# A change to a kernel

A Trainium2 kernel in raw Bass. Each change is traced through the code before it is run; then its result is given, and at the end why.

## The inputs

From the reference program:

~~~python
D_MODEL = 1024
BATCH = 1
SEQ = 512
DEPTH = 1
CHUNK = 64
EPS = 1e-6
MLA_HEADS = 8
MLA_Q_RANK = 384
MLA_KV_RANK = 256
MLA_NOPE = 64
MLA_ROPE = 32
MLA_V = 64
MLA_QK = MLA_NOPE + MLA_ROPE
ROPE_THETA = 10000.0
Q_BLOCK = 128
RWKV_HEADS = 8
RWKV_HEAD = 64
RWKV_DIM = RWKV_HEADS * RWKV_HEAD
W_LORA = 64
A_LORA = 64
G_LORA = 128
LN_X_EPS = 64e-5
MIX_WIDTH = MLA_HEADS * MLA_V + RWKV_DIM
MLA_COLS = MLA_Q_RANK + MLA_KV_RANK + MLA_ROPE
RWKV_COLS = 3 * RWKV_DIM + W_LORA + A_LORA + G_LORA
IN_COLS = MLA_COLS + RWKV_COLS
MLA_SPLITS = (MLA_Q_RANK, MLA_Q_RANK + MLA_KV_RANK)
RWKV_SPLITS = (RWKV_DIM, 2 * RWKV_DIM, 3 * RWKV_DIM, 3 * RWKV_DIM + W_LORA, 3 * RWKV_DIM + W_LORA + A_LORA)
PEER_HEADS = 8
N_KEYS = 128
N_EXPERTS = N_KEYS * N_KEYS
PEER_DQ = 256
PEER_DHALF = PEER_DQ // 2
PEER_TOPK = 16
TOK_BLOCK = 128
CONV_CH = D_MODEL // 2
CONV_K = 31
CONV_GROUPS = 8
POOL_CH = D_MODEL // 2
POOL_WINDOWS = (2, 4, 8, 16)
N_POOL_GROUPS = len(POOL_WINDOWS)
FFN_K = 3
def setup_inputs(seed=0):
    out = dict(first_inputs(seed))
    for name, value in second_inputs(seed + 1).items():
        if name != "x":
            out[name + "_2"] = value
    return out
def setup_inputs(seed=0):
    import zlib
    import numpy as np
    out = dict(_drawn_inputs(seed))
    spreads = {}
    factors = {'g_cq': 2.83,
     'g_qnorm': 2.874,
     'g_knorm': 3.053,
     'g_attn_out': 9.706,
     'w2': 2.963,
     'a0': 2.846,
     'ln_x_w': 14.013,
     'ln_x_b': 13.756,
     'g_ffn': 8.037,
     'b_ada_2': 8.0,
     'b_dw_a_2': 8.0,
     'ln_a_g_2': 200.0,
     'ln_a_b_2': 200.0,
     'pool_scale_2': 164.107,
     'ln1_b_2': 2.854,
     'b_dw_f_2': 27.502,
     'ln2_b_2': 2.831}
    for name, (base, spread) in spreads.items():
        noise = np.random.default_rng([zlib.crc32(name.encode()), seed]).standard_normal(out[name].shape)
        drawn = base * np.exp(spread * noise) if base else spread * noise
        out[name] = __import__('jax').numpy.asarray(drawn.astype(out[name].dtype))
    for name, factor in factors.items():
        out[name] = (out[name] * factor).astype(out[name].dtype)
    return out
~~~

## The kernel

This version passes the check below. Parts that the changes do not touch are left out, as marked.

~~~python
from contextlib import ExitStack
import numpy as np
import concourse.bass as bass
from concourse import mybir
ALU = mybir.AluOpType
ACT = mybir.ActivationFunctionType
F32 = mybir.dt.float32
I32 = mybir.dt.int32
U32 = mybir.dt.uint32
AX = mybir.AxisListType.X
P = 128
S = 512
NT = S // P
D = 1024
KD = D // P
EPS = 1e-6
LN_EPS = 1e-5
H = 8
DQK = 96
DN = 64
DR = 32
HALF = DR // 2
QR = 384
KVR = 256
MLA_COLS = QR + KVR + DR
RD = 512
RM = RD // P
LN_X_EPS = 64e-5
KAPPA = float(np.exp(-0.5))
LEVELS = 7
NK = 128
TOPK = 16
NSEL = H * TOPK
RING = 8
SEVEN = 28
def ring_slot(turn):
    return turn % 7 if turn < SEVEN else (turn - SEVEN) % RING
def ring_before(turn):
    if turn == SEVEN + 7:
        return None
    before = turn - (7 if turn < SEVEN + 7 else RING)
    return before if before >= 0 else None
def ring_uses(turn):
    before = ring_before(turn)
    return 1 if before is None else 1 + ring_uses(before)
CONV_K = 31
SHARED = 10
POOL = (2, 4, 8, 16)
D_FF = 2816
NF = D_FF // P
ALPHA = 2.0 ** 0.25
DIAG_AT, ROWS_AT = 0, 17
ADD_AT, BACK_AT, NORM_AT, TURN_AT, EXP_AT = 1, 3, (7, 10, 13), 15, 119
STEPS = 32
PARTS = 4
HEADS = H // PARTS
PSEL = NSEL // PARTS
PART_STEPS = 19
PART_AT = [None] + [2 + 20 * i for i in range(PARTS - 1)]
PART_EXP, PART_GATES = 15, 22
LAG = 2
MIX_FROM = 14
MIX_NORM_AT = {2: (29, 31, 34, 36), 3: (39, 41, 44, 46)}
MIX_TURN_AT = {2: 39, 3: 49}
QUERY_FROM, QUERY_TO = 53, 114
def select_at(t):
    return [62 + 7 * i // 4 for i in range(STEPS)] if t == 1 else [15 + 3 * i for i in range(STEPS)]
GATES_AT = 124
HALF_FROM, GATED_TO, MUL_AT, CONV_FROM = 20, 47, 53, 57
EARLY = 26
def half_steps(t, k):
    if t < 3 or k < HALF_FROM:
        return range(0)
    if k < GATED_TO:
        at = [64 * (k + i - HALF_FROM) // (GATED_TO - HALF_FROM) for i in (0, 1)]
    else:
        at = [64 + (8 * EARLY - 64) * (k + i - GATED_TO) // (P - GATED_TO) for i in (0, 1)]
    return range(*at)
def conv_steps(t, k):
    if t < 3 or k < CONV_FROM:
        return range(0)
    return range(3 * (k - CONV_FROM) // 2, 3 * (k + 1 - CONV_FROM) // 2)
CH = 4096
NWR = 3
JOBS = [
    ("hT", 4, 4), ("pm", 4, 4), ("cT", 3, 2), ("q", 4, 4), ("kv", 4, 4), ("qkT", 14, 8),
    ("att", 38, 64), ("pr", 2, 0), ("ada0", 1, 0), ("lora", 12, 0), ("ada1", 19, 0), ("kn", 0, 5), ("bonus", 0, 1),
    ("tok", 0, 4),
    ("inv", 8, 4), ("tok2", 4, 4), ("invz", 24, 44), ("chain", 17, 28),
    ("wo0", 0, 2), ("x0", 1, 1), ("pq0", 16, 0), ("s0", 4, 0), ("yT", 1, 1), ("wo", 0, 2),
    ("yT2", 2, 2), ("xT", 1, 1), ("pq", 16, 0), ("s", 4, 0), ("wo2", 8, 0), ("pq2", 16, 0), ("s2", 8, 0), ("acc", 46, 10), ("in2", 24, 4), ("ln", 0, 2), ("yb", 0, 8),
    ("pw", 0, 8), ("wout", 3, 13), ("up", 44, 0), ("down", 4, 4), ("end", 0, 0),
]
FIRST_A, FIRST_D = {}, {}
_a = _d = 0
for _name, _na, _nd in JOBS:
    FIRST_A[_name], FIRST_D[_name] = _a, _d
    _a, _d = _a + _na, _d + _nd
PR_EARLY, PR_IN_ATT = 6, 12
def pr_after(u):
    m = PR_EARLY + (u - 2) // 3
    return m if (u - 2) % 3 == 0 and PR_EARLY <= m < PR_IN_ATT else None
def unit_job(u):
    return FIRST_A["att"] + u + sum(pr_after(v) is not None for v in range(u))
def pr_job(m):
    if m < PR_EARLY:
        return FIRST_A["qkT"] + m
    return FIRST_A["att"] + 4 * (m - PR_EARLY) + 3 if m < PR_IN_ATT else FIRST_A["pr"] + m - PR_IN_ATT
def chain_a(c):
    return FIRST_A["chain"] + 3 * c + (0, 2, 4, 5)[c]
def ada_job(i):
    if i >= 10:
        return chain_a(i - 10) + 3
    return FIRST_A["ada1"] + 2 * (i - 1) if i > 0 else FIRST_A["ada0"]
SCORE_AT = 117
def last_steps(k):
    return range(min(4 * k, 4 * KD), min(4 * k + 4, 4 * KD))
FIRST_SCORE_AT = 11
def mix_steps(k):
    if k < MIX_FROM:
        return range(0)
    return range(min(3 * (k - MIX_FROM) // 2, 4 * KD), min(3 * (k + 1 - MIX_FROM) // 2, 4 * KD))
def query_steps(k):
    if k < QUERY_FROM:
        return range(0)
    at = [P * (k + i - QUERY_FROM) // (QUERY_TO - QUERY_FROM) for i in (0, 1)]
    return range(min(at[0], P), min(at[1], P))
PQ_SECOND = [12, 13, 14, 15, 0, 1, 2, 3, 4, 5, 6, 7, 8, 9, 10, 11]
def half_job(b):
    return FIRST_A["acc"] + 16 + b + (2 if b >= EARLY else 0)
def back_job(t):
    return FIRST_A["acc"] + (0, 4, 8, 16 + EARLY)[t]
PQ_THIRD = [8, 9, 10, 11, 4, 5, 6, 7, 12, 13, 14, 15, 0, 1, 2, 3]
def _cols(items):
    at, n = {}, 0
    for name, w in items:
        at[name] = (n, n + w)
        n += w
    return at, n
CONST, NCONST = _cols([("ident", P), ("ones", P), ("sel", P), ("lowrow", P), ("negrow", P),
                       ("level", LEVELS * P), ("strict", P), ("incl", P), ("heads", P), ("head2", 2),
                       ("invfreq", HALF), ("iota", TOPK), ("cnt", 4 * 16)])
VECS = [("g_mix", 8), ("mu", 14), ("g_cq", 3), ("g_ckv", 2), ("w0", 4), ("a0", 4), ("k_k", 4), ("k_a", 4),
        ("r_k", 4), ("c", 8), ("b_mod", 32), ("w_conv", 4 * CONV_K), ("b_conv", 4), ("ln_a_g", 4),
        ("ln_a_b", 4), ("pool_scale", 8), ("w_ff", 44 * 3), ("b_ff", 44)]
VEC, NVEC = _cols(VECS)
ROW1, NROW1 = _cols([("g_q", DQK), ("g_k", DQK), ("g_attn", RD), ("ln_x_w", RD), ("ln_x_b", RD)])
ROW2, NROW2 = _cols([("b_g1", D), ("b_g2", D), ("ln1_g", D), ("ln1_b", D), ("ln2_g", D), ("ln2_b", D)])
def constants():
    c = np.zeros((P, NCONST), np.float32)
    def put(name, v):
        a, b = CONST[name]
        c[:, a:b] = v
    i, j = np.arange(P)[:, None], np.arange(P)[None, :]
    put("ident", i == j)
    put("ones", 1.0)
    put("sel", (i % 32 == 0) & (j == 0))
    lev = [((j & (1 << l)) > 0) & ((i & (1 << l)) == 0) & ((i >> (l + 1)) == (j >> (l + 1)))
# ... lines 159 to 173 left out
def build(nc, x, pos, cst, vec, row1, gffn, row2, w_in, w_uq, w_uk, w_uv, lora, w_o, w_pq, keys, uv,
          w_ada, w_in2, w_pw, w_pool, w_out, w_up, w_down, out):
    with ExitStack() as ctx:
        def sb(name, shape, dt=F32):
            return ctx.enter_context(nc.sbuf_tensor(name, shape, dt))
        X = sb("X", [P, NT, D])
        HN = sb("HN", [P, NT, D])
        HT = sb("HT", [P, KD, S])
        WR = sb("WR", [P, NWR, CH])
        AR = sb("AR", [P, 22784])
        C = sb("C", [P, NCONST])
        V = sb("V", [P, NVEC])
        RW = sb("RW", [P, 2048])
        SC = sb("SC", [P, 1288])
        PA = ctx.enter_context(nc.psum_tensor("PA", [P, 4, 512], F32))
        PD = ctx.enter_context(nc.psum_tensor("PD", [P, 4, 512], F32))
        def cc(name):
            return C[:, CONST[name][0]:CONST[name][1]]
        def vv(name, m=None):
            a, b = VEC[name]
            return V[:, a:b] if m is None else V[:, a + m:a + m + 1]
        def r1(name):
            return RW[:, ROW1[name][0]:ROW1[name][1]]
        def ar(a, n, *dims):
            v = AR[:, a:a + n]
            if len(dims) == 1:
                return v.rearrange("p (a b) -> p a b", a=dims[0])
            if len(dims) == 2:
                return v.rearrange("p (a b c) -> p a b c", a=dims[0], b=dims[1])
            return v
        ident = cc("ident")
        LV = cc("level").rearrange("p (l n) -> p l n", n=64)
# ... lines 206 to 217 left out
        for nm in names:
            s[nm] = ctx.enter_context(nc.semaphore(nm))
        w_sem = [ctx.enter_context(nc.semaphore(f"w_slot{i}")) for i in range(NWR + 6)]
        uv_full = [ctx.enter_context(nc.semaphore(f"uv_full{i}")) for i in range(RING)]
        n = {nm: 0 for nm in names}
        def tell(ins, name):
            n[name] += 1
            ins.then_inc(s[name], 1)
        QK = ar(0, 6144).rearrange("p (t g d) -> p t g d", t=NT, g=2 * H)
        QKT = ar(6144, 8192, 2 * H)
        VA = ar(14336, 2048, NT)
        CT = ar(16384, 2560, 5)
        PM = ar(18944, 2688, NT)
        PB = ar(18944, 1024, 2)
        PT = ar(19968, 1024, 2)
        RT, KT, VT, LT = (ar(2048 * i, 2048, 4) for i in range(4))
        SG, CS, AT, KK, GT, E1, E2 = (ar(2048 * i, 2048, 4) for i in range(4, 11))
        RAW = ar(16384, 4 * 513, 4)
        RAWX = ar(20992, 3 * 513, 3)
        def raw_rows(m):
            return RAW[:, m % 7, :] if m % 7 < 4 else RAWX[:, m % 7 - 4, :]
        VTOK = HT[:, 0:4, :]
        KTOK, BTOK = SG, CS
        MT, CTL, XI, ZI = VT, LT, E1, E2
        XP = HT[:, 4:8, :]
        XTS = WR[:, 0, :].rearrange("p (q c n) -> p q c n", q=4, n=P)
        UR64 = HN[0:64, :, 512:1024]
        BY_HALF = [0, 2, 4, 6, 1, 3, 5, 7]
        def XT(h):
            a = 512 * BY_HALF.index(h)
            return WR[:, 0, a:a + 512]
        MATS = [ar(4096, 3072).rearrange("p (m h n) -> p m h n", m=3, h=H),
                ar(18432, 3072).rearrange("p (m h n) -> p m h n", m=3, h=H)]
        FS = [ar(4096 + 3072, 1024, 2), ar(18432 + 3072, 1024, 2)]
        UV = AR[:, 0:RING * 2048].rearrange("p (r n) -> p r n", r=RING)
        QPT0 = ar(18432, 2048, 16)
        QPT = [ar(18432, 2048, 16), WR[:, 2, 2048:4096].rearrange("p (m n) -> p m n", m=16), ar(18432, 2048, 16)]
        ADAROW = [HN[:, i % 2 if i < 10 else 2, 512:1024] for i in range(12)]
        SS = [ar(20480, 2048), None, ar(20480, 2048), RW]
        def score(t, g):
            return HT[:, g // 2, P * (g % 2):P * (g % 2) + P] if t == 1 else SS[t][:, P * g:P * g + P]
        CAND = ar(16384, 2048)
        GF = C[:, CONST["lowrow"][0]:CONST["lowrow"][0] + D]
        ROWDIAG = CAND
# ... lines 262 to 266 left out
        def y0(k):
            return HT[:, 4 + k // 2, P + P * (k % 2):2 * P + P * (k % 2)]
        def y0_half(i):
            return HT[:, 4 + 2 * i:6 + 2 * i, P:3 * P].rearrange("p a (b n) -> p a b n", b=2)
        def x0(k):
            return HT[:, 4 + k, 3 * P:4 * P] if k < 4 else HT[:, k, 0:P]
        SGA = ar(0, 2048, 4)
        PO = ar(0, 2048, 4)
        YAP = ar(2048, 4 * 542, 4)
        UP = ar(4216, 4 * 528, 4)
        CV = ar(6328, 2048, 4)
        GA = ar(8376, 4096, 8)
        GB = ar(12472, 4096, 8)
        R2 = ar(16600, NROW2)
        MG = HT
        EQ = VT
        FT = ar(0, NF * S, NF)
        HT4 = ar(11264, 4096, 8)
        UR = HN.rearrange("p a b -> p (a b)")[:, 0:4 * 514].rearrange("p (a b) -> p a b", a=4)
        UC = HT[:, 0:4, :]
        sc_at = [0]
        def small(w, dt=F32):
            a = sc_at[0]
            sc_at[0] += w
            assert sc_at[0] <= 1288, sc_at[0]
            v = SC[:, a:a + w]
            return v if dt is F32 else v.bitcast(dt)
# ... lines 294 to 316 left out
        GATE = lvl[:, 1024:1280].rearrange("p (r n) -> p r n", r=2)
        IDX = lvl[:, 768:1024].rearrange("p (r n) -> p r n", r=2).bitcast(U32)
        UP1 = [lvl[:, 0:768].rearrange("p (a b) -> p a b", a=2), SC[:, t_end:t_end + 768].rearrange("p (a b) -> p a b", a=2)]
        DOT = small(RING)
        GEL = small(RING)
        csil2 = small(8)
        STATE = [tmid, HN[:, NT - 1, 512:1024]]
        ffst = small(14 * NT)
        chunks = []
        HOME = [WR[:, i, :] for i in range(NWR)] + [ar(4096 * i, 4096) for i in range(3)] + [ar(14336, 2048), WR[:, 2, 2048:4096], WR[:, 2, 0:2048]]
        SLOTS = []
        def col_chunk(w, c0, w_cols, chan, job, k=KD):
            chunks.append((k * w_cols, w[:, c0:c0 + w_cols].rearrange("(k p) n -> p k n", p=P), k, chan, job))
# ... lines 330 to 368 left out
        EARLIER = [[j for j in range(i) if SLOTS[j] == SLOTS[i]] for i in range(len(chunks))]
        s_down = ctx.enter_context(nc.semaphore("down_chunk"))
        CNUM = {}
# ... lines 372 to 378 left out
        def chunk(pe, number, k=None):
            cols, _, kk, _, _ = chunks[number]
            pe.wait_ge(w_sem[SLOTS[number]], 16 * (len(EARLIER[number]) + 1))
            return HOME[SLOTS[number]][:, 0:cols].rearrange("p (k n) -> p k n", k=k or kk)
# ... lines 383 to 428 left out
        def _(pe):
            cnt = {"a": 0, "d": 0}
            def bank(chan):
                j = cnt[chan]
                cnt[chan] += 1
                if j >= 4:
                    pe.wait_ge(s[chan + "_free"], j - 3)
                return (PA if chan == "a" else PD)[:, j % 4, :]
            def full(chan, ins):
                ins.then_inc(s[chan + "_full"], 1)
            def transposes(chan, srcs, rows=P, cols=P):
                b = bank(chan)
                for i, src in enumerate(srcs):
                    ins = nc.tensor.transpose(b[0:cols, rows * i:rows * i + rows], src, ident[0:rows, 0:rows])
                full(chan, ins)
            def product(chan, pairs, w=512, rows=P):
                b = bank(chan)[0:rows, 0:w]
                for i, (lhsT, rhs) in enumerate(pairs):
                    ins = nc.tensor.matmul(b, lhsT, rhs, start=(i == 0), stop=(i == len(pairs) - 1))
                full(chan, ins)
            def turn_block(ready, t, chans):
                pe.wait_ge(s[ready], t + 1)
                for i in range(2):
                    transposes(chans[i], [HN[:, t, P * k:P * k + P] for k in range(4 * i, 4 * i + 4)])
            def turn(ready, count=1):
                for k in range(KD):
                    if k == 0:
                        pe.wait_ge(s[ready], NT * count)
                    transposes("ad"[k % 2], [HN[:, t, P * k:P * k + P] for t in range(NT)])
# ... lines 458 to 480 left out
            def projection(m):
                w = chunk(pe, CNUM["pr"] + m // 4)
                product("a", [(w[:, k, P * (m % 4):P * (m % 4) + P], HT[:, k, :]) for k in range(KD)])
# ... lines 484 to 512 left out
            def modulation_rows(i):
                w = chunk(pe, CNUM["ada"] + i)
                b = bank("a")
                for k in range(KD):
                    o = 32 * (k % 4)
                    ins = nc.tensor.matmul(b[o:o + 32, :], csil2[:, k:k + 1].broadcast_to([P, 32]), w[:, k, :],
                                           start=(k < 4), stop=(k >= 4))
                full("a", ins)
            def modulation_columns(i):
                pe.wait_ge(s["a_free"], ada_job(i) + 1)
                b = bank("a")
                for m in range(4):
                    ins = nc.tensor.matmul(b[:, m:m + 1], ADAROW[i][:, P * m:P * m + P], cc("sel")[:, 0:1],
                                           start=True, stop=True)
                full("a", ins)
            def modulation(first, last):
                for i in range(first, last):
                    modulation_rows(i)
                    if 0 < i < 10:
                        modulation_columns(i - 1)
# ... lines 533 to 579 left out
            def half_blocks(chan, pairs, upper=False):
                b = bank(chan)
                for i in range(8):
                    for o in ((0,) if upper else (0, 64)):
                        lhsT, rhs, at = pairs(i, o)
                        ins = nc.tensor.matmul(b[at:at + 64, 64 * i:64 * i + 64], lhsT, rhs, start=True, stop=True)
                full(chan, ins)
            def token_block(z, q, i, o):
                h = BY_HALF[2 * q + i // 4]
                hd, tok = 64 * (h % 2), P * (i % 4) + o
                return z[hd:hd + 64, h // 2, tok:tok + 64]
            def block(z, q, i, o):
                return z[o:o + 64, q, 64 * i:64 * i + 64]
# ... lines 593 to 623 left out
            def matrices(c):
                sl = slice(P * c, P * c + P)
                for left, right in ((KT, KK), (KT, RT), (AT, RT)):
                    both = [bank("d"), bank("d")]
                    for q in range(4):
                        for odd in range(2):
                            o = 64 * odd
                            ins = nc.tensor.matmul(both[odd][:, P * q:P * q + P], left[o:o + 64, q, sl],
                                                   right[o:o + 64, q, sl], start=True, stop=True)
                            if q == 3:
                                full("d", ins)
            def in_halves(b, hv, pairs):
                for i, (lhsT, rhs) in enumerate(pairs):
                    for o in (0, 64):
                        ins = nc.tensor.matmul(b[o:o + 64, hv], lhsT[:, o:o + 64], rhs, start=(i == 0),
                                               stop=(i == len(pairs) - 1))
                return ins
# ... lines 641 to 695 left out
            def scores(q, g4):
                b = bank("a")
                for i in range(4):
                    g = 4 * g4 + i
                    ins = nc.tensor.matmul(b[:, P * i:P * i + P], q[:, g, :], kw[:, g, :], start=True, stop=True)
                full("a", ins)
# ... lines 702 to 718 left out
            def mix_step(c):
                t, half, k = 2 + c // (2 * KD), c // KD % 2, c % KD
                if k == 0:
                    b_mix[0] = bank("a")
                ins = nc.tensor.matmul(b_mix[0], HT[:, k, P * t:P * t + P], w_mix[half][:, k, :],
                                       start=(k == 0), stop=(k == KD - 1))
                if k == KD - 1:
                    full("a", ins)
            b_pq = [None]
            def first_query_step(j, k):
                m = PQ_SECOND[j]
                wq = chunk(pe, CNUM["pq"] + m // 4)
                if k == 0:
                    b_pq[0] = bank("a")
                ins = nc.tensor.matmul(b_pq[0][:, 0:P], wq[:, k, P * (m % 4):P * (m % 4) + P], HT[:, k, P:2 * P],
                                       start=(k == 0), stop=(k == KD - 1))
                if k == KD - 1:
                    full("a", ins)
            def query_step(c):
                m, k = PQ_THIRD[c // KD], c % KD
                wq = chunk(pe, (CNUM["pq0"], CNUM["pq1"], CNUM["pq"] + 2, CNUM["pq3"])[m // 4])
                if c == 0:
                    pe.wait_ge(s["a_free"], FIRST_A["pq2"])
                if k == 0:
                    b_pq[0] = bank("a")
                ins = nc.tensor.matmul(b_pq[0][:, 0:2 * P], wq[:, k, P * (m % 4):P * (m % 4) + P], HT[:, k, 2 * P:S],
                                       start=(k == 0), stop=(k == KD - 1))
                if k == KD - 1:
                    full("a", ins)
            b_half = [None]
            def half_step(c):
                m, k = c // KD, c % KD
                w = chunk(pe, CNUM["in2a"] + m // 4)
                if c == 0:
                    pe.wait_ge(s["a_free"], half_job(0))
                if k == 0:
                    b_half[0] = bank("a")
                ins = nc.tensor.matmul(b_half[0][:, 0:3 * P], w[:, k, P * (m % 4):P * (m % 4) + P], HT[:, k, 0:3 * P],
                                       start=(k == 0), stop=(k == KD - 1))
                if k == KD - 1:
                    full("a", ins)
            for j in range(12):
                for k in range(KD):
                    first_query_step(j, k)
            for t in range(NT):
                acc = [bank("d"), bank("d")]
                for k in range(NSEL):
                    if k == BACK_AT and t > 0:
                        turn_block("sum_out", t - 1, "aa")
                    for i in (2, 3):
                        if t == 0 and k == MIX_TURN_AT[i]:
                            turn_block("xn2", i, "aa")
                    if k == TURN_AT and t > 0:
                        turn_block("xn3", t - 1, "aa")
                    if k == ROWS_AT and t == NT - 1:
                        pe.wait_ge(s["rowdiag"], 8)
                        for i in range(4):
                            product("a", [(cc("ones"), ROWDIAG[:, 512 * i:512 * i + 512])])
                    j = ring_slot(NSEL * t + k)
                    pe.wait_ge(s["scaled"], NSEL * t + k + 1)
                    for i in range(KD):
                        ins = nc.tensor.matmul(acc[i // 4][:, P * (i % 4):P * (i % 4) + P],
                                               UV[:, j, D + P * i:D + P * i + P], ident,
                                               start=(k == 0 and i % 4 == 0), stop=(k == NSEL - 1 and i % 4 == 3),
                                               is_transpose=True)
                        if k == NSEL - 1 and i % 4 == 3:
                            full("d", ins)
                    if k < NSEL - 1:
                        ins.then_inc(s["uv_used"], 1)
                    for c in half_steps(t, k):
                        half_step(c)
                    if t == 0:
                        for c in last_steps(k):
                            first_query_step(12 + c // KD, c % KD)
                        if FIRST_SCORE_AT <= k < FIRST_SCORE_AT + 4:
                            if k == FIRST_SCORE_AT:
                                pe.wait_ge(s["a_free"], FIRST_A["s"])
                            scores(QPT[0], k - FIRST_SCORE_AT)
                        for c in mix_steps(k):
                            mix_step(c)
                        for c in query_steps(k):
                            query_step(c)
                        if SCORE_AT <= k < SCORE_AT + 8:
                            if k == SCORE_AT:
                                kw = chunk(pe, CNUM["keys2"], 16)
                                pe.wait_ge(s["a_free"], FIRST_A["s2"])
                            scores(QPT[1 + (k - SCORE_AT) // 4], (k - SCORE_AT) % 4)
                pe.drain().then_inc(s["uv_used"], 1)
            turn_block("sum_out", NT - 1, "aa")
            for c in range(8 * EARLY, 27 * KD):
                half_step(c)
            turn_block("xn3", NT - 1, "dd")
            for c in range(27 * KD, 28 * KD):
                half_step(c)
            pe.wait_ge(s["d_free"], FIRST_D["in2"])
            w = chunk(pe, CNUM["in2"])
            for m in range(4):
                product("a", [(w[:, k, P * m:P * m + P], HT[:, k, 3 * P:S]) for k in range(KD)], P)
            for i in range(1, 7):
                w = chunk(pe, CNUM["in2"] + i)
                for m in range(4):
                    if i == 6 and m == 1:
                        pe.wait_ge(s["conv"], 3)
                        pe.wait_ge(s["conv3"], 1)
                        product("d", [(cc("ones"), CV[:, q, :]) for q in range(4)])
                    product("d" if i == 1 else "a",
                            [(w[:, k, P * m:P * m + P], HT[:, k, 3 * P:S]) for k in range(KD)], P)
            pe.wait_ge(s["convsq"], 4)
            product("d", [(cc("ones"), HN[:, q, 0:512]) for q in range(4)])
            w = chunk(pe, CNUM["pool"])
            pe.wait_ge(s["pooled"], 4)
            for m in range(8):
                product("d", [(w[:, m // 2, P * (m % 2):P * (m % 2) + P], PO[:, m // 2, :])])
            pe.wait_ge(s["silu"], 4)
            w = chunk(pe, CNUM["pw"])
            for m in range(8):
                product("d", [(w[:, k, P * m:P * m + P], CV[:, k, :]) for k in range(4)])
            pe.wait_ge(s["merged"], 8)
            w = [chunk(pe, CNUM["wout"] + half) for half in range(2)]
            for t in range(NT):
                for half in range(2):
                    product("d", [(MG[:, k, P * t:P * t + P], w[half][:, k, :]) for k in range(KD)])
                if t >= 1:
                    turn_block("xn4", t - 1, "ad")
            pe.wait_ge(s["a_free"], FIRST_A["up"])
            pe.wait_ge(s["d_free"], FIRST_D["up"] - 2)
            w = chunk(pe, CNUM["up"])
            first = [bank("a") for m in range(4)]
            for m in range(4):
                for k in range(KD):
                    nc.tensor.matmul(first[m][:, 0:S - P], w[:, k, P * m:P * m + P], HT4[:, k, 0:S - P],
                                     start=(k == 0), stop=(k == KD - 1))
            turn_block("xn4", NT - 1, "dd")
            pe.wait_ge(s["d_free"], FIRST_D["up"])
            for m in range(4):
                for k in range(KD):
                    ins = nc.tensor.matmul(first[m][:, S - P:S], w[:, k, P * m:P * m + P], HT4[:, k, S - P:S],
                                           start=(k == 0), stop=(k == KD - 1))
                full("a", ins)
            for i in range(1, 11):
                w = chunk(pe, CNUM["up"] + i)
                for m in range(4):
                    product("a", [(w[:, k, P * m:P * m + P], HT4[:, k, :]) for k in range(KD)])
            banks = [[bank("a") for _ in range(NT)], [bank("d") for _ in range(NT)]]
            def down(w, i, kk, t, half):
                k = 4 * i + kk
                ins = nc.tensor.matmul(banks[half][t], FT[:, k, P * t:P * t + P],
                                       w[:, kk, 512 * half:512 * half + 512],
                                       start=(k == 0), stop=(k == NF - 1))
                if k == NF - 1:
                    full("ad"[half], ins)
            for i in range(3):
                w = chunk(pe, CNUM["down"] + i)
                for kk in range(4):
                    pe.wait_ge(s["ff"], 4 * i + kk + 1)
                    for t in range(NT):
                        for half in range(2):
                            down(w, i, kk, t, half)
                pe.drain().then_inc(s_down, 1)
            w = [None] * 3
            pe.wait_ge(s["ff"], NF)
            for t in range(NT):
                for half in (1, 0):
                    for i in range(3, 6):
                        if t == 0 and half == 1:
                            w[i - 3] = chunk(pe, CNUM["down"] + i)
                        for kk in range(w[i - 3].shape[1]):
                            down(w[i - 3], i, kk, t, half)
        @block.scalar
        def _(act):
            A = nc.scalar.activation
            def take():
                j = n["a_free"]
                act.wait_ge(s["a_full"], j + 1)
                return PA[:, j % 4, :]
            def link():
                act.wait_ge(s["act"], n["act"])
            def turned(dst, scale=None, bias=None):
                for k in range(0, KD, 2):
                    tell(A(dst[:, k, :], take(), ACT.Identity, scale=scale(k) if scale else 1.0,
                           bias=bias(k) if bias else 0.0), "a_free")
            def turned_block(dst, t, k0, scale=None, bias=None):
                b = take()
                if scale is None:
                    tell(nc.scalar.copy(dst[:, k0:k0 + 4, P * t:P * t + P],
                                        b.rearrange("p (k n) -> p k n", k=4)), "a_free")
                    return
                for i in range(4):
                    k = k0 + i
                    tell(A(dst[:, k, P * t:P * t + P], b[:, P * i:P * i + P], ACT.Identity, scale=scale(k),
                           bias=bias(k)), "a_free" if i == 3 else "act")
            def roots(*tiles):
                for v in tiles:
                    act.wait_ge(s["var"], n["rstd"] + 1)
                    tell(A(v, v, ACT.Sqrt), "rstd")
            def ffv(t):
                return ffst[:, 14 * t + 13:14 * t + 14]
# ... lines 916 to 933 left out
            def raw(m):
                b = take()
                if m == 0:
                    act.wait_ge(s["raw_used"], 2)
                if m >= 7:
                    act.wait_ge(s["raw_used"], m - 4)
                tell(nc.scalar.copy(raw_rows(m)[:, 1:513], b), "a_free")
# ... lines 941 to 964 left out
            def modulation(first, last):
                for i in range(first, last):
                    tell(nc.scalar.copy(ADAROW[i], take()), "a_free")
                    if 0 < i < 10:
                        modulation_columns(i - 1)
            def modulation_columns(i):
                tell(nc.scalar.copy(modr[:, 4 * i:4 * i + 4], take()[:, 0:4]), "a_free")
# ... lines 972 to 1031 left out
            def part_exp(i):
                act.wait_ge(s["topk"], i + 1)
                g_ = GATE[:, 0, PSEL * i:PSEL * i + PSEL]
                tell(A(g_, g_, ACT.Exp), "geluv")
# ... lines 1036 to 1040 left out
            def scores(t, g4):
                b = take()
                if t == 1:
                    tell(nc.scalar.copy(HT[:, 2 * g4:2 * g4 + 2, 0:2 * P], b.rearrange("p (k n) -> p k n", k=2)), "a_free")
                else:
                    tell(nc.scalar.copy(SS[t][:, 512 * g4:512 * g4 + 512], b), "a_free")
            def query_both(j):
                b = take()
                for t in (2, 3):
                    ins = nc.scalar.copy(QPT[t - 1][:, PQ_THIRD[j], :], b[:, P * (t - 2):P * (t - 1)])
                    tell(ins, "a_free" if t == 3 else "act")
            def first_query(j):
                tell(nc.scalar.copy(QPT[0][:, PQ_SECOND[j], :], take()[:, 0:P]), "a_free")
            def mix_copy(b):
                tell(nc.scalar.copy(HN[:, 2 + b // 2, 512 * (b % 2):512 * (b % 2) + 512], take()), "a_free")
            def gate_exp(t):
                act.wait_ge(s["topk"], t + PARTS)
                tell(A(GATE[:, t % 2, :], GATE[:, t % 2, :], ACT.Exp), "geluv")
            for j in range(12):
                first_query(j)
            def turned_both(t):
                for k0 in (0, 4):
                    turned_block(HT, t, k0, lambda k: modc[:, 8 + k:9 + k], lambda k: modc[:, k:k + 1])
            def half_copy(b):
                q, m = divmod(b, 4)
                dst = (SGA1[:, m, :], YAP1[:, m, 30:414], UP1[m // 2][:, m % 2, :], GA1[:, m, :], GA1[:, 4 + m, :],
                       GB1[:, m, :], GB1[:, 4 + m, :])[q]
                tell(nc.scalar.copy(dst, take()[:, 0:3 * P]), "a_free")
                if b == 3:
                    act.wait_ge(s["a_free"], half_job(3) + 1)
                    tell(A(SGA1, SGA1, ACT.Sigmoid), "siga")
            def sum_back(t):
                for half in range(2):
                    tell(nc.scalar.copy(HN[:, t, 512 * half:512 * half + 512], take()), "a_free")
            def evictions(t, k):
                for c in half_steps(t, k):
                    if c % KD == KD - 1:
                        half_copy(c // KD)
                if t > 0 or k < 0:
                    return
                for c in last_steps(k):
                    if c % KD == KD - 1:
                        first_query(12 + c // KD)
                if FIRST_SCORE_AT <= k < FIRST_SCORE_AT + 4:
                    scores(1, k - FIRST_SCORE_AT)
                for c in mix_steps(k):
                    if c % KD == KD - 1:
                        mix_copy(c // KD)
                for c in query_steps(k):
                    if c % KD == KD - 1:
                        query_both(c // KD)
                if SCORE_AT <= k < SCORE_AT + 8:
                    scores(2 + (k - SCORE_AT) // 4, (k - SCORE_AT) % 4)
            for t in range(NT):
                for k in range(NSEL):
                    j = ring_slot(NSEL * t + k)
                    turn_ = NSEL * t + k
                    if t > 0 and k == BACK_AT + 1:
                        sum_back(t - 1)
                    if t > 0 and k == NORM_AT[1] - 1:
                        roots(ffv(t - 1))
                    if t > 0 and k == TURN_AT + 2:
                        turned_both(t - 1)
                    if t + 1 < NT and k == EXP_AT:
                        gate_exp(t + 1)
                    for i in range(1, PARTS):
                        if t == 0 and k == PART_AT[i] + PART_EXP:
                            part_exp(i)
                    for i in (2, 3):
                        if t == 0 and k == MIX_NORM_AT[i][1] + 1:
                            roots(st_a[:, i:i + 1])
                        if t == 0 and k == MIX_TURN_AT[i] + 2:
                            for k0 in (0, 4):
                                turned_block(HT, i, k0)
                    if t == NT - 1 and k == ROWS_AT + 1:
                        for i in range(4):
                            tell(nc.scalar.copy(RW[:, 512 * i:512 * i + 512], take()), "a_free")
                    if k == 0:
                        act.wait_ge(s["gates"], 1 if t == 0 else t + PARTS)
                    if t == 0 and k > 0 and k % PSEL == 0:
                        act.wait_ge(s["gates"], k // PSEL + 1)
                    act.wait_ge(s["dots"], turn_ + 1)
                    tell(A(GEL[:, j:j + 1], DOT[:, j:j + 1], ACT.Gelu), "gelu")
                    act.wait_ge(s["gelu"], turn_ + 1)
                    tell(A(GEL[:, j:j + 1], GEL[:, j:j + 1], ACT.Copy, scale=GATE[:, t % 2, k:k + 1]), "gated")
                    act.wait_ge(s["gated"], turn_ + 1)
                    tell(A(UV[:, j, D:2 * D], UV[:, j, D:2 * D], ACT.Copy, scale=GEL[:, j:j + 1]), "scaled")
                    evictions(t, k - LAG)
            for k in range(NSEL - LAG, NSEL):
                evictions(NT - 1, k)
            sum_back(NT - 1)
            roots(ffv(NT - 1))
            for b_ in range(EARLY, 28):
                half_copy(b_)
            act.wait_ge(s["d_full"], FIRST_D["acc"] + 8)
            for i in range(2):
                ins = nc.scalar.copy(UP[:, 2 * i:2 * i + 2, 16:400], UP1[i])
                tell(ins, "moved" if i == 1 else "act")
            for m in range(4):
                tell(A(SGA[:, m, 3 * P:S], take()[:, 0:P], ACT.Sigmoid), "a_free")
            act.wait_ge(s["yam"], 2)
            tell(nc.scalar.copy(CV[:, :, 0:3 * P], CV1), "moved")
            for m in range(4):
                tell(nc.scalar.copy(UP[:, m, 400:528], take()[:, 0:P]), "a_free")
            tell(A(GA[:, :, 0:3 * P], GA1, ACT.Sigmoid), "moved")
            tell(A(GB[:, :, 0:3 * P], GB1, ACT.Sigmoid), "moved")
            for m in range(8):
                tell(A(GA[:, m, 3 * P:S], take()[:, 0:P], ACT.Sigmoid), "a_free")
            for m in range(8):
                tell(A(GB[:, m, 3 * P:S], take()[:, 0:P], ACT.Sigmoid), "a_free")
            roots(HN[:, 0, 512:1024])
            for q in range(4):
                act.wait_ge(s["silu_in"], q + 1)
                tell(A(CV[:, q, :], CV[:, q, :], ACT.Silu, scale=vv("ln_a_g", q), bias=vv("ln_a_b", q)), "silu")
            for t in range(NT):
                if t >= 1:
                    turned_block(HT4, t - 1, 0, lambda k: modc[:, 24 + k:25 + k], lambda k: modc[:, 16 + k:17 + k])
                roots(ffv(t), ffv(t))
            for j in range(NF):
                for i in range(2):
                    b = take()
                    q = 2 * (j % 2) + i
                    act.wait_ge(s["upraw_used"], max(1, 2 * (j - 2) + i + 2))
                    tell(nc.scalar.copy(UR[:, q, 2:514], b), "a_free")
                if j >= 1:
                    act.wait_ge(s["gelu_in"], j)
                    tell(A(UC[:, 2 * ((j - 1) % 2) + 1, :], UC[:, 2 * ((j - 1) % 2) + 1, :],
                           ACT.Gelu_apprx_tanh), "ffgelu")
            act.wait_ge(s["gelu_in"], NF)
            tell(A(UC[:, 2 * ((NF - 1) % 2) + 1, :], UC[:, 2 * ((NF - 1) % 2) + 1, :],
                   ACT.Gelu_apprx_tanh), "ffgelu")
            for t in range(NT):
                tell(nc.scalar.copy(HN[:, t, 0:512], take()), "a_free")
                roots(ffv(t))
        @block.vector
        def _(dve):
            tt, ts, stt = nc.vector.tensor_tensor, nc.vector.tensor_scalar, nc.vector.scalar_tensor_tensor
            ttr = nc.vector.tensor_tensor_reduce
            def take():
                j = n["d_free"]
                dve.wait_ge(s["d_full"], j + 1)
                return PD[:, j % 4, :]
            def link(ins=None, name="dve"):
                if ins is not None:
                    tell(ins, name)
                dve.wait_ge(s[name], n[name])
            def rstd(dst, scale, eps):
                w = dst.shape[-1]
                r_, v_ = root[:, 0:w], root[:, 16:16 + w]
                link(ts(v_, dst, scale, eps, ALU.mult, ALU.add))
                tell(nc.vector.tensor_copy(dst, v_), "var")
                dve.wait_ge(s["rstd"], n["var"])
                link(nc.vector.reciprocal(r_, dst))
                link(tt(v_, v_, r_, ALU.mult))
                link(stt(v_, v_, -0.5, r_, ALU.mult, ALU.mult))
                link(stt(dst, v_, 1.5, r_, ALU.add, ALU.mult))
            def turned_block(dst, t, scale=None, bias=None):
                b = take()
                if scale is None:
                    tell(nc.vector.tensor_copy(dst[:, 4:8, P * t:P * t + P],
                                               b.rearrange("p (k n) -> p k n", k=4)), "d_free")
                    return
                for k in range(4, 8):
                    tell(ts(dst[:, k, P * t:P * t + P], b[:, P * (k - 4):P * (k - 4) + P], scale(k), bias(k),
                            ALU.mult, ALU.add), "d_free" if k == 7 else "dve")
            def turned(dst, scale=None, bias=None):
                for k in range(1, KD, 2):
                    b = take()
                    if bias:
                        tell(ts(dst[:, k, :], b, scale(k), bias(k), ALU.mult, ALU.add), "d_free")
                    elif scale:
                        tell(ts(dst[:, k, :], b, scale(k), None, ALU.mult), "d_free")
                    else:
                        tell(nc.vector.tensor_copy(dst[:, k, :], b), "d_free")
            def rms_rows(ready):
                for t in range(NT):
                    link(ttr(HN[:, t, :], X[:, t, :], X[:, t, :], 1.0, 0.0, ALU.mult, ALU.add, st_a[:, t:t + 1]))
                rstd(st_a[:, 0:NT], 1.0 / D, EPS)
                for t in range(NT):
                    tell(ts(HN[:, t, :], X[:, t, :], st_a[:, t:t + 1], None, ALU.mult), ready)
            def rms_row(ready, t, gain):
                link(ttr(HN[:, t, :], X[:, t, :], X[:, t, :], 1.0, 0.0, ALU.mult, ALU.add, st_a[:, t:t + 1]))
                rstd(st_a[:, t:t + 1], 1.0 / D, EPS)
                tell(stt(HN[:, t, :], X[:, t, :], st_a[:, t:t + 1], gain, ALU.mult, ALU.mult), ready)
# ... lines 1225 to 1227 left out
            TWO_PI = [6.28125, 0.0019350051879882812, 3.0199159819567e-07]
            MAGIC = 12582912.0
# ... lines 1230 to 1252 left out
            TMP = HN[:, 0:2, :].rearrange("p a b -> p (a b)")
# ... lines 1254 to 1306 left out
            def mix(m):
                dst = (RT, KT, VT, LT)[m // 4][:, m % 4, :]
                dve.wait_ge(s["a_free"], pr_job(m) + 1)
                raw = raw_rows(m)
                link(tt(dst, raw[:, 0:512], raw[:, 1:513], ALU.subtract))
                link(stt(dst, dst, vv("mu", m), raw[:, 1:513], ALU.mult, ALU.add), "raw_used")
                tell(dve.nop(), "prt")
# ... lines 1314 to 1396 left out
            def heads_of(z):
                return z.rearrange("p (h d) -> p h d", h=H)
            def attention_squares(t):
                o3 = heads_of(HN[:, t, 0:512])
                link(tt(heads_of(tmid), o3, o3, ALU.mult))
                at = 32 * (t // 2) + 8 * (t % 2)
                link(nc.vector.tensor_reduce(cosb[:, at:at + 8], heads_of(tmid), AX, ALU.add))
            def attention_variance(p):
                v_ = cosb[:, 32 * p:32 * p + 16]
                link(ts(sinb[:, 32 * p:32 * p + 16], v_, 1.0 / 64, EPS, ALU.mult, ALU.add))
                tell(nc.vector.tensor_copy(v_, sinb[:, 32 * p:32 * p + 16]), "var")
            def attention_rstd(p, roots_done):
                v_, w_, r_ = cosb[:, 32 * p:32 * p + 16], sinb[:, 32 * p:32 * p + 16], sinb[:, 32 * p + 16:32 * p + 32]
                dve.wait_ge(s["rstd"], roots_done)
                link(nc.vector.reciprocal(r_, v_))
                link(tt(w_, w_, r_, ALU.mult))
                link(stt(w_, w_, -0.5, r_, ALU.mult, ALU.mult))
                link(stt(v_, w_, 1.5, r_, ALU.add, ALU.mult))
            def attention_scale(t):
                o3 = heads_of(HN[:, t, 0:512])
                at = 32 * (t // 2) + 8 * (t % 2)
                link(tt(o3, o3, cosb[:, at:at + 8].unsqueeze(2).broadcast_to([P, H, 64]), ALU.mult))
                link(tt(HN[:, t, 0:512], HN[:, t, 0:512], r1("g_attn"), ALU.mult))
            def attention_norm(lev, q):
                if lev < 3:
                    if q < 2:
                        attention_squares(2 * (lev - 1) + q)
                    elif q == 2:
                        attention_variance(lev - 1)
                elif lev < 5:
                    if q == 0:
                        attention_rstd(lev - 3, n["var"] - (4 - lev))
                    elif q < 3:
                        attention_scale(2 * (lev - 3) + q - 1)
            def blocks(z):
                return z.rearrange("p (c n) -> p c n", c=8)
            def mask64(m_):
                return m_.unsqueeze(1).broadcast_to([P, 8, 64])
# ... lines 1435 to 1475 left out
            def by_chunk(z):
                return z.rearrange("p (c n) -> p c n", c=NT)
            def mask(m_):
                return m_.unsqueeze(1).broadcast_to([P, NT, P])
# ... lines 1480 to 1501 left out
            def matrices(c):
                for m, mk in enumerate(("strict", "incl", "incl")):
                    for odd in range(2):
                        b = take()
                        tell(tt(MATS[c % 2][:, m, odd:H:2, :], by_chunk(b), mask(cc(mk)), ALU.mult),
                             "d_free")
# ... lines 1508 to 1539 left out
            def projected(t):
                for half in range(2):
                    b = take()
                    xs = X[:, t, 512 * half:512 * half + 512]
                    link(tt(xs, xs, b, ALU.add), "d_free")
                rms_row("xn2", t, GF)
# ... lines 1546 to 1607 left out
            def gates(t):
                dve.wait_ge(s["geluv"], t + PARTS)
                g3 = GATE[:, t % 2, :].rearrange("p (h k) -> p h k", h=H)
                link(nc.vector.tensor_reduce(gmx[:, 0:8], g3, AX, ALU.add))
                link(nc.vector.reciprocal(gmx[:, 8:16], gmx[:, 0:8]))
                link(tt(g3, g3, gmx[:, 8:16].unsqueeze(2).broadcast_to([P, H, TOPK]), ALU.mult), "gates")
# ... lines 1614 to 1657 left out
            def gates_part(part):
                dve.wait_ge(s["geluv"], part + 1)
                g3 = GATE[:, 0, PSEL * part:PSEL * part + PSEL].rearrange("p (h k) -> p h k", h=HEADS)
                link(nc.vector.tensor_reduce(gmx[:, 0:HEADS], g3, AX, ALU.add))
                link(nc.vector.reciprocal(gmx[:, 8:8 + HEADS], gmx[:, 0:HEADS]))
                link(tt(g3, g3, gmx[:, 8:8 + HEADS].unsqueeze(2).broadcast_to([P, HEADS, TOPK]), ALU.mult), "gates")
# ... lines 1664 to 1681 left out
            def layer_rows(ready, t, src, dst, gain=None, shift=None):
                st = ffst[:, 14 * t:14 * t + 14]
                for i in range(2):
                    tell(nc.vector.bn_stats(st[:, 6 * i:6 * i + 6], src[:, 512 * i:512 * i + 512]), "dve")
                link()
                link(nc.vector.bn_aggr(st[:, 12:14], st[:, 0:12]))
                rstd(st[:, 13:14], 1.0, LN_EPS)
                if gain is None:
                    tell(ts(dst, src, st[:, 12:13], st[:, 13:14], ALU.subtract, ALU.mult), ready)
                else:
                    link(stt(dst, src, st[:, 12:13], gain, ALU.subtract, ALU.mult))
                    link(stt(dst, dst, st[:, 13:14], shift, ALU.mult, ALU.add), ready)
# ... lines 1694 to 1720 left out
            def modulation_sums():
                dve.wait_ge(s["a_free"], FIRST_A["ada1"] + 23)
                for o in (0, 16):
                    src_ = modr[:, 24 * o // 16:24 * o // 16 + 16]
                    link(tt(modc[:, o:o + 16], src_, vv("b_mod")[:, o:o + 16], ALU.add))
                    link(ts(modc[:, o + 8:o + 16], modc[:, o + 8:o + 16], 1.0, None, ALU.add))
            def sum_out(t):
                for half in range(2):
                    b = take()
                    ins = nc.vector.tensor_copy(HN[:, t, 512 * half:512 * half + 512], b)
                    link(ins, "d_free")
                tell(dve.nop(), "sum_out")
            def added(t):
                dve.wait_ge(s["a_free"], back_job(t) + 2)
                link(tt(X[:, t, :], X[:, t, :], HN[:, t, :], ALU.add))
            def conv_step(c):
                j_, m = divmod(c, 4)
                w = vv("w_conv")[:, CONV_K * m:CONV_K * m + CONV_K]
                link()
                if j_ == 0:
                    dve.wait_ge(s["yam"], 1)
                    ins = ts(CV1[:, m, :], YAP1[:, m, 0:3 * P], w[:, 0:1], vv("b_conv", m), ALU.mult, ALU.add)
                else:
                    ins = stt(CV1[:, m, :], YAP1[:, m, j_:j_ + 3 * P], w[:, j_:j_ + 1], CV1[:, m, :],
                              ALU.mult, ALU.add)
                tell(ins, "dve" if c < 4 * CONV_K - 1 else "yam")
# ... lines 1747 to 1806 left out
            def last_tap(m, j):
                w = vv("w_conv")[:, CONV_K * m:CONV_K * m + CONV_K]
                cv = CV[:, m, 3 * P:S]
                if j == 0:
                    return ts(cv, YAP[:, m, 3 * P:S], w[:, 0:1], vv("b_conv", m), ALU.mult, ALU.add)
                return stt(cv, YAP[:, m, 3 * P + j:S + j], w[:, j:j + 1], cv, ALU.mult, ALU.add)
            made = [0, 0, 0, 0]
            def taps(blocks, first, last):
                for j in range(first, last):
                    for m in blocks:
                        if j > 0:
                            dve.wait_ge(s["taps"], made[m])
                        done = j == CONV_K - 1
                        tell(last_tap(m, j), "conv" if done else "taps")
                        made[m] = n["taps"]
# ... lines 1822 to 1858 left out
            def r2(name):
                return R2[:, ROW2[name][0]:ROW2[name][1]]
# ... lines 1861 to 1880 left out
            def gated(j):
                dve.wait_ge(s["ffgelu"], j + 1)
                v_ = UC[:, 2 * (j % 2), :]
                link(tt(FT[:, j, :], v_, UC[:, 2 * (j % 2) + 1, :], ALU.mult), "ff")
# ... lines 1885 to 1944 left out
            def joined(ins, name="pooling"):
                tell(ins, name)
                pool.wait_ge(s[name], n[name])
# ... lines 1948 to 1980 left out
def kernel(**inputs):
# ... lines 1982 to 1985 left out
    def f(name):
        return _np.asarray(inputs[name])
    def cols(v):
        return _np.ascontiguousarray(_np.asarray(v).reshape(-1, P).T)
    def rows(*vs):
        return _np.ascontiguousarray(_np.broadcast_to(_np.concatenate([_np.asarray(v).reshape(-1) for v in vs])[None], (P, sum(_np.asarray(v).size for v in vs))))
# ... lines 1992 to 2016 left out
    args = [nc.dram_tensor(k, v.shape, _mybir.dt.from_np(v.dtype), kind="ExternalInput").ap()
            for k, v in arrays.items()]
    out = nc.dram_tensor("out_0", (S, D), F32, kind="ExternalOutput").ap()
# ... lines 2020 to 2023 left out
~~~

## The check

Each version is built for the chip and then run in the instruction-level simulator with its race detector on. The run must end, and the outputs must be finite and agree with the reference within bounds. A version can fail by a data race, a semaphore race, a deadlock, NaN or inf, wrong values, a read of memory that it has not written, or a refusal by the build. The simulator fills memory that was never written with NaN and refuses most reads of bytes that still belong to an earlier tile. The race detector takes semaphore waits and drains, with what follows from them, as order. Queue order serves between TensorE's matmuls and transposes, except in the row-tile case below; on another engine it does not order a compute instruction's write after an earlier compute instruction's read, whatever the distance. It also counts as data races, when nothing orders them, two engines on one PSUM bank and 32-partition quadrant, reads included; two matmuls from different row tiles of one tiling mode into one bank and quadrant; and two Pool instructions in which different Q7 cores both read or both write the same 16 partitions, the cores being counted from each operand's start partition. A wait on an engine's compute instruction covers its earlier compute instructions. Most reads of SBUF or PSUM bytes last written under another tensor's name are refused, padding included.

## Change 1, to the kernel above

~~~diff
--- before.py
+++ after.py
@@ -67,7 +67,7 @@
     return [62 + 7 * i // 4 for i in range(STEPS)] if t == 1 else [15 + 3 * i for i in range(STEPS)]
 GATES_AT = 124
 HALF_FROM, GATED_TO, MUL_AT, CONV_FROM = 20, 47, 53, 57
-EARLY = 26
+EARLY = 28
 def half_steps(t, k):
     if t < 3 or k < HALF_FROM:
         return range(0)
~~~

### Trace

1. The diff has one hunk, which sets `EARLY` from 26 to 28. It reaches `half_steps` (PE and ACT, t=3), `half_job`, `back_job(3)`, the PE tail `range(8 * EARLY, 27 * KD)`, and the ACT tail `range(EARLY, 28)`. Touched: PA banks, `a_full`/`a_free` counts, and the weight chunks `in2a`. The SBUF layout is unchanged.

2. `half_steps(3, k)`: for k=20 the range is 64*0//27=0 to 64*1//27=2. At k=46 it ends at 64. At k=47 it runs 64 to 64+160*1//81=65. At k=87 it runs 64+160*40//81=143 to 64+160*41//81=144. At k=127 it ends at 64+160=224. So c = 0..223 runs inside the loop, which is all 28 blocks, where 208 steps (26 blocks) ran before. Each block takes one `bank("a")` and gives one `full("a")`.

3. ACT uses the same function through `evictions(t, k - LAG)`, with k=126,127 flushed after the loop. It calls `half_copy(0..27)` there. Destinations for b=26 and 27 are `GB1[:, 2..3, :]`, using q=6, which are the same places as before. Inside the loop the two sides agree.

4. Job numbers: t=1 and t=2 use 4 A jobs each, and t=3 uses 4 plus 4 `ROWDIAG` products, so half blocks begin at acc+16. Block 27 is acc+43. `turn_block("sum_out", NT - 1, "aa")` takes acc+44 and acc+45, and `back_job(3)` is 16+28=44. ACT's `sum_back(NT - 1)` follows block 27, so this closes; `JOBS` gives acc 46 A jobs.

5. Is the PE tail empty as well? `for c in range(8 * EARLY, 27 * KD)` is range(224, 216), which is empty. After `turn_block("xn3", NT - 1, "dd")` comes `for c in range(27 * KD, 28 * KD): half_step(c)`, which is a literal range, c=216..223. Block 27 therefore runs a second time. It takes `bank("a")` as job acc+46 and increments `a_full`.

6. ACT's side: `for b_ in range(EARLY, 28)` is range(28, 28), which is empty. No `half_copy` takes job acc+46. The next `take()` is `SGA[:, 0, 3 * P:S]` with `n["a_free"]` = acc+46, so it reads the duplicate of block 27. SGA m=1 then reads product m=0, and GB m=7 reads i=6, m=2. Every later A consumer is one job late; the first `turned_block(HT4, 0, 0, ...)` reads the last gate product. Finite but wrong values follow if the run gets that far.

7. Can the shift hang the PE? At `first = [bank("a") for m in range(4)]` the fourth bank now needs `a_free` >= FIRST_A["up"]+1. ACT's next job is already full, but its copy waits `upraw_used` >= 1, whose first increment is left out. A hang there stays open.

8. What weights does the duplicate read? `chunk(pe, CNUM["in2a"] + 6)` waits `w_sem` >= 16*(earlier+1), which was already met at the first use. If the slot has been refilled, that wait does not see it. The chunk's release job and the load loop are left out. In the printed lines `half_job` is called only with 0 and 3, so its branch `(2 if b >= EARLY else 0)` serves only unseen uses. It has effect only for blocks 26 and 27, which are in chunk 6; a release by block 27 fits.

9. Under that reading, release was half_job(27) = acc+16+27+2 = acc+45 and is now acc+43. It becomes true when ACT copies the in-loop block 27, before `sum_back(3)`. PE meanwhile still has to pass `sum_out` and `xn3` waits before the duplicate matmuls. The refill DMA writes the slot with no wait on those matmuls, and they have no wait on the DMA. The Trainium skill on DMA says that only the full completion increment shows that data has landed; the duplicate's wait is for the earlier load's count. That is an unordered write and read of one WR slot.

10. PSUM banks: PE's bank for job j waits `a_free` >= j-3, and ACT reads bank j%4 only after `a_full` >= j+1. Both count on one sequence, so the extra job gives no bank conflict. `HT[:, k, 0:3 * P]` read by the duplicate is disjoint from the columns 3P:S that the last `turned_both` half on DVE writes.

11. Weighing: a pass is excluded by steps 5 and 6, since PE makes one A job that ACT never expects. The A stream being one job off is certain on every schedule and gives wrong values. Ahead of it lies the re-read of chunk 6 after its release, a race if its slot is refilled on block 27's count, which the branch in `half_job` points to; the load lines themselves are unseen. The race would be met first, so the forecast is a data race, with wrong values next and a hang at `up` behind.

Verdict before the run: it fails with a data race (chance of passing: 2 in 100).

### Result

The version failed with a data race.

~~~text
RaceCondition: Single-core race (core 0)
READ(WR) without proper synchronization with prior op WRITE(WR) that updates w_slot0 to 208, but this READ only waited on w_slot0 >= 192. The prior op is SDMA packets on HWDGE queue of SP (qSPDynamicHW) engines 0,1,2,3,4,5,6,7,8,9,10,11,12,13,14,15 (#51 on engine 0).
Prior Instruction I-144 :  SP DMACopy wait:S[a_full]>=279 out=[dt.float32@WR_set:[[12288, 128], [512, 8], [1, 512]]] in=[dt.float32@in_w_in2_set+1024:[[3584, 128], [458752, 8], [1, 512]]] queue=qSPDynamicHW mode=Copy oob_is_err=True cce_op=AluOpType.bypass single_packet=False ant_dge_precooked=True  update:S[w_slot0]+=16
Current Instruction I-9393 :  PE Matmult wait:S[a_free]>=278 out=[dt.float32@PA_set+512:[[2048, 128], [1, 384]]] in=[dt.float32@HT_set:[[4096, 128], [1, 384]], dt.float32@WR_set+384:[[12288, 128], [1, 128]]] start_tensor_calc=True stop_tensor_calc=False tile_size=(128, 128) tile_position=(0, 0) 
~~~

## Trying a fix

Steps 5, 8 and 9 hold. Release `a_full` >= 279 is job 278, acc+43, in-loop block 27; the matmul's `a_free` >= 278 marks job 281, acc+46, the duplicate from `range(27 * KD, 28 * KD)`. That range must start no earlier than `8 * EARLY`; ACT's tail already does.

~~~diff
--- before.py
+++ after.py
@@ -809,5 +809,5 @@
                 half_step(c)
             turn_block("xn3", NT - 1, "dd")
-            for c in range(27 * KD, 28 * KD):
+            for c in range(max(8 * EARLY, 27 * KD), 28 * KD):
                 half_step(c)
             pe.wait_ge(s["d_free"], FIRST_D["in2"])
~~~

With `EARLY` at 28 both PE tails are empty. `sum_out` ends the 46 A jobs at 280, the SGA products start at 281, and ACT's takes agree, so both the late read of slot 0 and the shifted stream go. The remaining risk is in left-out lines: a load or a consumer may have relied on blocks 26 and 27 coming after the loop, or `GB1` may overlap bytes still live inside it. A pass is more likely than not. Chance of passing: 72 in 100.

The patched version passed the check.

The pass confirms that the repeated block was the fault and that no load or consumer in left-out lines needed blocks 26 and 27 after the loop, a risk the forecast guessed at. The patch cures the fault, adds no wait and keeps `EARLY = 28` whole. No second printed tail starts from a literal block. The patched version was not run on a chip. The try's "Steps 5, 8 and 9 hold" is too wide: the race argument of step 9 holds, but one of its sentences is false, as told below.

## Why change 1 failed

The rule is in the message, and the Trainium skill's DMA page agrees: only the full completion increment shows landed data, so a wait for an older load's count orders nothing against a newer one. Before the change block 27 ran once, in the tail, and `half_job(27)` was 280, so the refill came after it. A chip would be harmed: the race spoils only an unwanted product, but the extra A job shifts every later ACT `take()`.

The trace in hindsight. Step 5 found the repeat, and steps 8 and 9 decided the race.

Step 3 is false in "Destinations for b=26 and 27 are `GB1[:, 2..3, :]`": q=6 selects `GB1[:, 4 + m, :]`, so with m = 2 and 3 they are `GB1[:, 6, :]` and `GB1[:, 7, :]`; nothing later rests on it. Step 9 is false in "It becomes true when ACT copies the in-loop block 27": the refill waits on `a_full`, which PE raises when it finishes that block. Step 10 names its writer without support in "the last `turned_both` half on DVE": the printed `turned_both` is an ACT function, called for t - 1 = 0..2 only. Both "dd" banks of the last block go to DVE, whose copies are in lines left out.

Steps 8 and 9 guessed at the hidden load loop; the result confirms release on block 27, at acc+43.

The shifted A stream of step 6 follows from the printed code but was not reached. The hang of step 7 rests on an unseen increment and stays open. The patched version has neither, since the extra job is gone.

To carry over. When a constant moves loop trips from a tail into the main loop, check each tail loop for bounds written as literals, and recount jobs on both engines and the job on which each weight slot is released.
